# A change to a kernel

A Trainium2 kernel in raw Bass. Each change is traced through the code before it is run; then its result is given, and at the end why.

## The inputs

From the reference program:

~~~python
D_MODEL = 1024
BATCH = 1
SEQ = 512
DEPTH = 2
DEC_BATCH = 8
DEC_SEQ = 1
PAST_LEN = 256
PAGE_SIZE = 128
GROUP_W = D_MODEL // 4
HEAD_DIM = 64
N_HEADS_A = GROUP_W // HEAD_DIM
N_KV_HEADS = N_HEADS_A
N_IDX_HEADS = 8
IDX_DIM = 32
TOPK_MAX = 256
Q_BLOCK = 128
ROPE_THETA = 500000.0
B_W = GROUP_W
B_CONV = 3
C_W = GROUP_W
C_CONV = 31
D_HEAD_DIM = 64
D_HEADS = GROUP_W // D_HEAD_DIM
D_W = D_HEADS * D_HEAD_DIM
D_GROUPS = 2
D_STATE = 128
D_CONV = 4
D_XBC = D_W + 2 * D_GROUPS * D_STATE
SSD_CHUNK = 128
A_W = N_HEADS_A * HEAD_DIM
KV_W = N_KV_HEADS * HEAD_DIM
MIX_W = A_W + B_W + C_W + D_W
IN_SIZES = (A_W, KV_W, KV_W, N_IDX_HEADS * IDX_DIM, IDX_DIM, N_IDX_HEADS, B_W, B_W, B_W, 2 * C_W, D_W, D_XBC, D_HEADS)
IN_W = sum(IN_SIZES)
D_FF = -(-8 * D_MODEL // (3 * 256)) * 256
RMS_EPS = 1e-6
LN_EPS = 1e-5
kernel_name = 'hybrid_dsa_conv_ssd_decoder_step'
~~~

The reference program's inputs, by name, type and shape:

~~~text
x_prompt: float32 [1, 512, 1024]
x_sample: float32 [8, 1, 1024]
cache_k: float32 [2, 20, 128, 4, 64]
cache_v: float32 [2, 20, 128, 4, 64]
cache_kidx: float32 [2, 20, 128, 32]
page_table: int32 [8, 2]
state_bconv: float32 [2, 8, 2, 256]
state_cconv: float32 [2, 8, 30, 256]
state_dconv: float32 [2, 8, 3, 768]
state_ssm: float32 [2, 8, 4, 64, 128]
w_in: float32 [2, 1024, 3372]
w_out: float32 [2, 1024, 1024]
g_pre_mix: float32 [2, 1024]
g_post_mix: float32 [2, 1024]
g_pre_ffn: float32 [2, 1024]
g_post_ffn: float32 [2, 1024]
bconv_w: float32 [2, 3, 256]
cconv_w: float32 [2, 31, 256]
cconv_b: float32 [2, 256]
cln_g: float32 [2, 256]
cln_b: float32 [2, 256]
dconv_w: float32 [2, 4, 768]
dconv_b: float32 [2, 768]
dt_bias: float32 [2, 4]
a_log: float32 [2, 4]
d_skip: float32 [2, 4]
d_norm: float32 [2, 256]
ffn_gate: float32 [2, 1024, 2816]
ffn_up: float32 [2, 1024, 2816]
ffn_down: float32 [2, 2816, 1024]
~~~

## The kernel

This version passes the check below. Parts that the changes do not touch are left out, as marked.

~~~python
from contextlib import ExitStack
import numpy as np
import concourse.bass as bass
from concourse import mybir
F32 = mybir.dt.float32
I32 = mybir.dt.int32
ALU = mybir.AluOpType
ACT = mybir.ActivationFunctionType
AX = mybir.AxisListType
P = 128
D_MODEL, SEQ, DEPTH, NS, PAST, PAGE = 1024, 512, 2, 8, 256, 128
HEADS, HD, IH, ID = 4, 64, 8, 32
TOPK_PROMPT, TOPK_SAMPLE = 128, 64
THETA = 500000.0
B_CONV, C_CONV, D_CONV = 3, 31, 4
D_FF = 2816
N_STATE = 128
W = 256
T = SEQ + NS
HALF = T // 2
KC = D_MODEL // P
FFC = D_FF // P
QT = SEQ // P
TOK_W = 4 * W + ID + IH
FEAT0 = TOK_W
DT0 = FEAT0 + 9 * W
RMS_EPS, LN_EPS = 1e-6, 1e-5
MASKED = -1e30
TAKEN = -3e38
SLOTS = 4
SLAB = KC * W
ROWS_A = [("g_pre_mix", 8), ("g_post_mix", 8), ("g_pre_ffn", 8), ("g_post_ffn", 8), ("bconv_w", 6),
          ("cconv_w", 62), ("cconv_b", 2), ("cln_g", 2), ("cln_b", 2), ("d_norm", 2)]
ROWS_B = [("dconv_w", 24), ("dconv_b", 6)]
AT = {}
for _rows, _base in ((ROWS_A, 0), (ROWS_B, sum(n for _, n in ROWS_A))):
    for _name, _n in _rows:
        AT[_name] = _base
        _base += _n
NA_ROWS, NB_ROWS = sum(n for _, n in ROWS_A), sum(n for _, n in ROWS_B)
CONST = {}
# ... lines 42 to 49 left out
N_CONST = _at
def shape_constants():
    c = np.zeros((P, N_CONST), np.float32)
    def put(name, v):
        a, n = CONST[name]
        c[:, a:a + n] = np.asarray(v, np.float32).reshape(P, n)
# ... lines 56 to 65 left out
        half = rot // 2
# ... lines 67 to 73 left out
    a, _ = CONST["eps"]
    c[:, a], c[:, a + 1] = RMS_EPS, LN_EPS
    return c
def hybrid_decoder(nc, d, out):
# ... lines 78 to 80 left out
    def sb(name, shape, dt=F32):
        return ctx.enter_context(nc.sbuf_tensor(name, shape, dt))
    sems = []
    def sem(name):
        sems.append(ctx.enter_context(nc.semaphore(name)))
        return sems[-1]
    with ctx:
        cst = sb("cst", [P, N_CONST])
        x = sb("x", [P, KC, T])
        u = sb("u", [P, KC, T])
        ring = sb("ring", [P, SLOTS, SLAB])
        hid = sb("hid", [P, FFC * T])
        par = sb("par", [P, NA_ROWS + NB_ROWS])
        small = sb("small", [P, 64])
        pages = sb("pages", [1, 2 * NS], I32)
        tok8 = sb("tok8", [NS, TOK_W])
        ya = sb("ya", [P, 2, T])
        ctx_b = sb("ctx_b", [P, 2, NS, B_CONV])
        ctx_c = sb("ctx_c", [P, 2, NS, C_CONV])
        ctx_d = sb("ctx_d", [P, 6, NS, D_CONV])
# ... lines 101 to 103 left out
        arena = sb("arena", [P, 11424])
        side = sb("side", [P, 7200])
        PS = ctx.enter_context(nc.psum_tensor("PS", [P, 8, 512], F32))
        def view(t, at, *dims):
            n = int(np.prod(dims))
            v = t[:, at:at + n]
            names = "abcd"[:len(dims)]
            if len(dims) == 1:
                return v
            return v.rearrange(f"p ({' '.join(names)}) -> p {' '.join(names)}",
                               **{k: m for k, m in zip(names[:-1], dims[:-1])})
        def const(name):
            a, n = CONST[name]
            return cst[:, a:a + n]
        def pcol(name, i):
            return par[:, AT[name] + i:AT[name] + i + 1]
        ident, ones = const("ident"), const("ones")
        feat = view(hid, 0, 18, T)
        BX, GB, GC, GA, GG, ZG, XBC = 0, 2, 4, 6, 8, 10, 12
# ... lines 123 to 132 left out
        prob_t = view(arena, 9888, 2, SEQ)
        rope_a, rope_b = view(arena, 10912, 256), view(arena, 11168, 256)
        squares = view(arena, 3744, KC, T)
        rows_a, rows_b = view(arena, 7904, P), view(arena, 8032, P)
        rows_cc, rows_cb, rows_cd = view(arena, 8160, 2, W), view(arena, 8672, W), view(arena, 8928, 3 * W)
        h_t = view(arena, 2048, HEADS, HD)
        read_c = view(arena, 0, HEADS, SEQ)
# ... lines 140 to 166 left out
        pool_tmp = [arena[:, 10912:11424], sb("pool_tmp", [P, SEQ])[:, :]]
# ... lines 168 to 179 left out
        def pair(i):
            return PS[:, 2 * i:2 * i + 2, 0:HALF]
        def bank(i):
            return PS[:, i, :]
        def halves(ap):
            return ap.rearrange("p (h n) -> p h n", h=2)
        def row(t, l):
            return t[bass.ds(l, 1)]
        const_in, rows_in, sample_in = sem("const_in"), sem("rows_in"), sem("sample_in")
        x_turned, x_copied, x8_turned = sem("x_turned"), sem("x_copied"), sem("x8_turned")
        x_rows = view(arena, 0, QT, D_MODEL)
        x8 = side[0:NS, 0:D_MODEL]
        with nc.Block() as block:
            @block.sync
            def _(sp):
                sp.dma_start(cst[:, :], d["constants"]).then_inc(const_in, 16)
                for t in range(QT):
                    sp.dma_start(x_rows[:, t, :], d["x_prompt"][0, t * P:(t + 1) * P, :]).then_inc(rows_in, 16)
                sp.dma_start(x8, d["x_sample"].rearrange("b s f -> (b s) f")).then_inc(sample_in, 16)
                sp.dma_start(pages[:, :], d["page_table"].rearrange("(o b) g -> o (b g)", o=1)).then_inc(sample_in, 16)
                sp.wait_ge(sample_in, 32)
            @block.tensor
            def _(pe):
                pe.wait_ge(const_in, 16)
                pe.wait_ge(rows_in, 16 * QT)
                for c in range(KC):
                    for t in range(QT):
                        last = pe.transpose(bank(c)[:, t * P:(t + 1) * P], x_rows[:, t, c * P:(c + 1) * P], ident)
                    last.then_inc(x_turned, 1)
                pe.wait_ge(sample_in, 32)
                pe.wait_ge(x_copied, 1)
                for c in range(KC):
                    last = pe.transpose(bank(0)[:, c * NS:(c + 1) * NS], x8[:, c * P:(c + 1) * P], ident[0:NS, 0:NS])
                last.then_inc(x8_turned, 1)
            @block.vector
            def _(dve):
                for c in range(KC):
                    dve.wait_ge(x_turned, c + 1)
                    dve.tensor_copy(x[:, c, 0:SEQ], bank(c)).then_inc(x_copied, 1)
                dve.wait_ge(x8_turned, 1)
                dve.tensor_copy(x[:, :, SEQ:T], view(PS[:, 0, :], 0, KC, NS)).then_inc(x_copied, 1)
                dve.wait_ge(x_copied, KC + 1)
        nc.all_engine_barrier()
        kv_stored, stored, state_copied = sem("kv_stored"), sem("stored"), sem("state_copied")
        tails_stored, ssm_in = sem("tails_stored"), sem("ssm_in")
        N_KV, N_STATES, N_TAILS, N_SSM = 6, 3, 6, 2
        first_layer_sem = len(sems)
        params_in, scalars_in, states_in = sem("params_in"), sem("scalars_in"), sem("states_in")
        k_cache_in, v_cache_in, ki_cache_in = sem("k_cache_in"), sem("v_cache_in"), sem("ki_cache_in")
        slab_in = [sem(f"slab_in{i}") for i in range(SLOTS)]
        params_turned, params_ready = sem("params_turned"), sem("params_ready")
        states_turned, states_ready = sem("states_turned"), sem("states_ready")
        squares_ready, sums_ready, root_ready = sem("squares_ready"), sem("sums_ready"), sem("root_ready")
        normed, x_updated = sem("normed"), sem("x_updated")
# ... lines 234 to 244 left out
        vec, pool_step, conv_c_done, conv_c_started = sem("vec"), sem("pool_step"), sem("conv_c_done"), sem("conv_c_started")
# ... lines 246 to 262 left out
        FEAT_SLABS = [6, 7, 8, "dt", 4, 5, 3, 2, 0, 1]
        N_TOK, N_FEAT = 5, len(FEAT_SLABS)
# ... lines 265 to 267 left out
        GU_TURNS, DN_TURNS = 5, 4
# ... lines 269 to 272 left out
        FEAT_AT = {(s, c): i for i, (n, s, c) in enumerate(feat_tiles)}
        def feat_count(*chunks):
            return 1 + max(FEAT_AT[(c // 2, c % 2)] for c in chunks)
        DT_COUNT = 1 + FEAT_AT[("dt", None)]
        STEPS = [(blk, h) for blk in range(QT) for h in range(HEADS)]
        IDX = [(blk, h) for blk in range(1, QT) for h in range(IH)]
        with nc.Fori(0, DEPTH) as layer:
            with nc.Block() as block:
                @block.sync
                def _(sp):
                    l = layer
                    def used_up(n):
                        if n < N_TOK:
                            return tok_summed, (QT + 1) * (n + 1)
                        if n < OUT0:
                            return feat_summed, sum(1 for m, _, _ in feat_tiles if m <= n - N_TOK)
                        if n < GU0:
                            return out_summed, 2 * (n - OUT0 + 1)
                        return up_summed, 2 * ((n - GU0) // 2 + 1)
                    def slab(n, dst_w, src):
                        if n >= SLOTS:
                            sp.wait_ge(*used_up(n - SLOTS))
                        sp.dma_start(view(ring[:, n % SLOTS, :], 0, KC, W)[:, :, 0:dst_w], src)\
                          .then_inc(slab_in[n % SLOTS], 16)
                    def cols(name, a, w):
                        return row(d[name], l).rearrange("o (k p) n -> p (o k) n", p=P)[:, :, a:a + w]
                    for rows, tile in ((ROWS_A, rows_a), (ROWS_B, rows_b)):
                        at = 0
                        for name, n in rows:
                            src = row(d[name], l)
                            src = src.rearrange("o (c p) -> (o c) p", p=P) if src.ndim == 2 else \
                                src.rearrange("o t (c p) -> (o t c) p", p=P)
                            sp.dma_start(tile[at:at + n, :], src).then_inc(params_in, 16)
                            at += n
                    for n in range(2):
                        slab(n, W, cols("w_in", n * W, W))
                    per = 4 * (C_CONV - 1)
                    for half in range(2):
                        sp.dma_start(rows_cc[0:per, half, :], row(d["state_cconv"], l)[:, 4 * half:4 * half + 4]
                                     .rearrange("o b t c -> (o b t) c")).then_inc(states_in, 16)
                    sp.dma_start(rows_cb[0:2 * NS, :], row(d["state_bconv"], l)
                                 .rearrange("o b t c -> (o b t) c")).then_inc(states_in, 16)
# ... lines 315 to 336 left out
                    def ring_slot(n0, j):
                        return (n0 + j) % SLOTS
                    def gate_up(j, col):
                        src = row(d["ffn_up" if j % 2 else "ffn_gate"], l)\
                            .rearrange("o (k p) n -> p (o k) n", p=P)[:, :, bass.ds(col, W)]
                        slot = ring_slot(GU0, j)
                        sp.dma_start(view(ring[:, slot, :], 0, KC, W), src).then_inc(slab_in[slot], 16)
# ... lines 344 to 353 left out
                    def down(j, col):
                        src = row(d["ffn_down"], l).rearrange("o (k p) n -> p (o k) n", p=P)[
                            :, (j % 2) * 11:(j % 2) * 11 + 11, bass.ds(col, P)]
                        slot = ring_slot(DN0, j)
                        sp.dma_start(view(ring[:, slot, :], 0, 11, P), src).then_inc(slab_in[slot], 16)
# ... lines 359 to 366 left out
                def _(pe):
                    def slab_here(n):
                        pe.wait_ge(slab_in[n % SLOTS], 16 * (n // SLOTS + 1))
                        return view(ring[:, n % SLOTS, :], 0, KC, W)
                    pe.wait_ge(params_in, 16 * (len(ROWS_A) + len(ROWS_B)))
                    pe.transpose(bank(7)[:, 0:NA_ROWS], rows_a[0:NA_ROWS, :], ident[0:NA_ROWS, 0:NA_ROWS])
                    pe.transpose(bank(7)[:, NA_ROWS:NA_ROWS + NB_ROWS], rows_b[0:NB_ROWS, :],
                                 ident[0:NB_ROWS, 0:NB_ROWS]).then_inc(params_turned, 1)
                    def sum_squares(to, ready, first, each):
                        for k in range(KC):
                            pe.wait_ge(ready, first + each * (k + 1))
                            for h in range(2):
                                last = pe.matmul(to[:, h, :], ones, squares[:, k, h * HALF:(h + 1) * HALF],
                                                 start=(k == 0), stop=(k == KC - 1))
                        last.then_inc(sums_ready, 1)
                    sum_squares(pair(0), squares_ready, 0, 1)
                    pe.wait_ge(states_in, 64)
                    per = 4 * (C_CONV - 1)
                    for c in range(2):
                        for half in range(2):
                            at = (2 * c + half) * per
                            pe.transpose(bank(6)[:, at:at + per], rows_cc[0:per, half, c * P:(c + 1) * P],
                                         ident[0:per, 0:per])
                        pe.transpose(bank(5)[:, c * 16:(c + 1) * 16], rows_cb[0:16, c * P:(c + 1) * P], ident[0:16, 0:16])
                    for c in range(6):
                        last = pe.transpose(bank(5)[:, 32 + c * 24:32 + (c + 1) * 24], rows_cd[0:24, c * P:(c + 1) * P],
                                            ident[0:24, 0:24])
                    last.then_inc(states_turned, 1)
                    g = 0
                    pe.wait_ge(states_ready, 3)
                    pe.wait_ge(params_ready, 1)
                    for s in range(N_TOK):
                        w = W if s < 4 else ID + IH
                        wt = slab_here(s)
                        for t in range(QT + 1):
                            m = P if t < QT else NS
                            to = bank(2 + g % 6)[0:m, 0:w]
# ... lines 404 to 409 left out
                            last.then_inc(tok_summed, 1)
                            g += 1
                    pe.wait_ge(tok_ready, g)
                    for j, (src, c, need) in enumerate(((tok_q, 0, 1), (tok_q, 1, 1), (tok_k, 0, 2), (tok_k, 1, 2),
                                                        (tok_qi, 0, 3), (tok_qi, 1, 3), (ki_four, 0, 4))):
                        pe.wait_ge(rope_done, need)
                        if j == 0:
                            pe.wait_ge(root_ready, 1)
                        flat = src.rearrange("p t a b -> p t (a b)") if src.ndim == 4 else src
                        for t in range(QT):
# ... lines 420 to 435 left out
                    def spread(b):
                        if b >= 2:
                            pe.wait_ge(rows_used, b - 1)
                        pick = ident[0:NS, b:b + 1].broadcast_to([NS, P])
                        pe.matmul(bank(4 + 2 * (b % 2))[:, 0:W], pick, tok8[:, 0:W], start=True, stop=True)
                        pe.matmul(bank(5 + 2 * (b % 2))[:, 0:TOK_W - 3 * W], pick, tok8[:, 3 * W:TOK_W],
                                  start=True, stop=True).then_inc(rows_spread, 1)
# ... lines 443 to 595 left out
                        last = pe.transpose(to, feat[:, XBC + c, T - 11:T], ident)
                    last.then_inc(tails_turned, 1)
                    pe.wait_ge(cln_dve, 1)
                    pe.wait_ge(conv_c_done, 1)
                    pe.wait_ge(tails_ready, 4)
                    for c in range(2):
                        for h in range(2):
# ... lines 603 to 675 left out
                    def root_of(n, sums, scale, eps):
                        act.wait_ge(sums_ready, n + 1)
                        act.activation(halves(root[:, :]), sums, ACT.Sqrt, bias=const("eps")[:, eps:eps + 1], scale=scale)\
                           .then_inc(root_ready, 1)
# ... lines 680 to 697 left out
                    def feature_out(upto):
                        while feat_i[0] < upto:
                            i = feat_i[0]
                            n, s, c = feat_tiles[i]
                            act.wait_ge(feat_summed, i + 1)
                            if s == "dt":
                                act.copy(halves(temp[0:HEADS, 3, :]), pair(i % 2)[0:HEADS]).then_inc(feat_ready, 1)
                            else:
                                func = {GG // 2: ACT.Sigmoid, ZG // 2: ACT.Silu}.get(s, ACT.Copy)
                                act.activation(halves(feat[:, 2 * s + c, :]), pair(i % 2), func).then_inc(feat_ready, 1)
                            feat_i[0] += 1
# ... lines 709 to 816 left out
                def _(dve):
                    made = [0]
                    def step(ins):
                        ins.then_inc(vec, 1)
                        made[0] += 1
                    def settle():
                        dve.wait_ge(vec, made[0])
                    def normalise(n, source, gain, to):
                        dve.wait_ge(root_ready, n + 1)
                        step(dve.reciprocal(rstd[:, :], root[:, :]))
                        settle()
                        for k in range(KC):
                            dve.scalar_tensor_tensor(to[:, k, :], source[:, k, :], pcol(gain, k), rstd[:, :], ALU.mult, ALU.mult)\
                               .then_inc(normed, 1)
                    dve.wait_ge(params_turned, 1)
                    dve.tensor_copy(par[:, :], bank(7)[:, 0:NA_ROWS + NB_ROWS]).then_inc(params_ready, 1)
                    dve.wait_ge(params_ready, 1)
                    normalise(0, x, "g_pre_mix", u)
                    dve.wait_ge(states_turned, 1)
                    dve.tensor_copy(ctx_c[:, :, :, 0:C_CONV - 1].rearrange("p c b t -> p (c b) t"),
                                    view(PS[:, 6, :], 0, 2 * NS, C_CONV - 1)).then_inc(states_ready, 1)
                    dve.tensor_copy(ctx_b[:, :, :, 0:2].rearrange("p c b t -> p (c b) t"),
                                    view(PS[:, 5, :], 0, 2 * NS, 2)).then_inc(states_ready, 1)
                    dve.tensor_copy(ctx_d[:, :, :, 0:3].rearrange("p c b t -> p (c b) t"),
                                    view(PS[:, 5, :], 32, 6 * NS, 3)).then_inc(states_ready, 1)
                    def rope(v, heads, rot, tables, p, blocks):
                        half = rot // 2
                        n = blocks * heads
                        a = rope_a[0:p, 0:n * rot].rearrange("p (t h r) -> p t h r", h=heads, r=rot)
                        b = rope_b[0:p, 0:n * rot].rearrange("p (t h r) -> p t h r", h=heads, r=rot)
                        tabs = [const(x)[0:p].rearrange("p (t r) -> p t r", t=blocks).unsqueeze(2) for x in tables]
                        full, part = [p, blocks, heads, rot], [p, blocks, heads, half]
                        for t in range(blocks):
                            step(dve.tensor_tensor(a[:, t], v[:, t], tabs[0][:, t].broadcast_to([p, heads, rot]), ALU.mult))
                            step(dve.tensor_tensor(b[:, t, :, 0:half], v[:, t, :, half:rot],
                                                   tabs[1][:, t].broadcast_to([p, heads, half]), ALU.mult))
                            step(dve.tensor_tensor(b[:, t, :, half:rot], v[:, t, :, 0:half],
                                                   tabs[2][:, t].broadcast_to([p, heads, half]), ALU.mult))
                        settle()
                        for t in range(blocks):
                            last = dve.tensor_tensor(v[:, t], a[:, t], b[:, t], ALU.add)
                            if t < blocks - 1:
                                step(last)
                        return last
                    tab, tab_i = ("cos", "nsin", "sin"), ("cos_i", "nsin_i", "sin_i")
                    for s, (t, heads, width, rot, tb) in ((0, (tok_q, HEADS, HD, 16, tab)), (1, (tok_k, HEADS, HD, 16, tab)),
                                                          (3, (tok_qi, IH, ID, 8, tab_i)), (4, (kiw, 1, ID, 8, tab_i))):
                        dve.wait_ge(tok_ready, 5 * s + 4)
                        v = t[:, :, 0:heads * width].rearrange("p t (h c) -> p t h c", c=width)[:, :, :, 0:rot]
                        ins = rope(v, heads, rot, tb, P, QT)
                        if s < 4:
                            ins.then_inc(rope_done, 1)
                            dve.wait_ge(rope_done, 1 + (0, 1, None, 2)[s])
                        else:
                            step(ins)
# ... lines 872 to 978 left out
                    def conv(to, source, name, chunk, taps, bias, chunks):
                        w = lambda tap: pcol(name, tap * chunks + chunk)
                        if bias is None:
                            step(dve.tensor_scalar(to[:, 0:SEQ], source[:, 0:SEQ], w(taps - 1), None, ALU.mult))
                        else:
                            step(dve.tensor_scalar(to[:, 0:SEQ], source[:, 0:SEQ], w(taps - 1), bias, ALU.mult, ALU.add))
                        for back in range(1, taps):
                            settle()
                            step(dve.scalar_tensor_tensor(to[:, back:SEQ], source[:, 0:SEQ - back], w(taps - 1 - back),
                                                          to[:, back:SEQ], ALU.mult, ALU.add))
                    def conv8(to, window, name, taps, chunks, scratch, bias):
                        w = par[:, AT[name]:AT[name] + taps * chunks].rearrange("p (t c) -> p c t", c=chunks)
                        pr = scratch[:, 0:chunks * NS * taps].rearrange("p (c b t) -> p c b t", b=NS, t=taps)
                        for c in range(chunks):
                            step(dve.tensor_tensor(pr[:, c], window[:, c], w[:, c].unsqueeze(1).broadcast_to([P, NS, taps]), ALU.mult))
                        settle()
                        for c in range(chunks):
                            step(dve.tensor_reduce(to[:, c, SEQ:T], pr[:, c], AX.X, ALU.add))
                        settle()
                        if bias is not None:
                            for c in range(chunks):
                                step(dve.tensor_scalar(to[:, c, SEQ:T], to[:, c, SEQ:T], pcol(bias, c), None, ALU.add))
                            settle()
# ... lines 1002 to 1063 left out
                        cols = slice(c * P, (c + 1) * P)
                        step(dve.tensor_tensor_scan(csdt[0:HEADS, cols], ones[0:HEADS, :], e[:, cols], 0.0, ALU.mult, ALU.add))
                    dve.tensor_copy(csdt[0:HEADS, SEQ:T], e[:, SEQ:T]).then_inc(dt_dve, 1)
                    for j in range(len(STEPS) + 1):
                        if j < len(STEPS):
                            blk, h = STEPS[j]
                            keys = (blk + 1) * P
# ... lines 1071 to 1076 left out
                            settle()
                            dve.tensor_scalar(neg_max[:, j % 2:j % 2 + 1], top_max[:, j % 2:j % 2 + 1], -HD ** -0.5, None,
                                              ALU.mult).then_inc(logits_masked, 1)
                        if j >= 1:
                            i = j - 1
                            blk, h = STEPS[i]
                            keys = (blk + 1) * P
# ... lines 1084 to 1086 left out
                            settle()
                            dve.tensor_scalar(rect[:, i % 2, 0:keys], rect[:, i % 2, 0:keys], rden[:, b2], None, ALU.mult)\
                               .then_inc(prob_ready, 1)
                    dve.wait_ge(dt_pe, 1)
                    cs_dt = view(PS[:, 6, :], 0, QT, 64)
                    cs4, dt4, we4 = (t.rearrange("p (c h) -> p c h", h=HEADS) for t in (cst_tok, dt_tok, w_end))
                    step(dve.tensor_copy(cs4, cs_dt[:, :, 0:HEADS]))
# ... lines 1094 to 1198 left out
                    def add_normed(n, gain):
                        dve.wait_ge(root_ready, n + 1)
                        step(dve.reciprocal(rstd[:, :], root[:, :]))
                        settle()
                        for k in range(KC):
                            step(dve.scalar_tensor_tensor(u[:, k, :], u[:, k, :], pcol(gain, k), rstd[:, :], ALU.mult, ALU.mult))
                            settle()
                            dve.tensor_tensor(x[:, k, :], x[:, k, :], u[:, k, :], ALU.add).then_inc(x_updated, 1)
                    add_normed(1, "g_post_mix")
                    dve.sem_inc(hidden_ready, 2)
                    normalise(2, x, "g_pre_ffn", u)
                    dve.wait_ge(stored, layer * (16 * N_SSM) + 16 * N_SSM)
                    with dve.Fori(0, FFC // 2) as i:
                        for c in range(2):
                            dve.wait_ge(gate_ready, i * 2 + (c + 1))
# ... lines 1214 to 1219 left out
                def _(pool):
                    l = layer
                    def tokens(t):
                        return row(t, l)[0:1, 0].rearrange("o (t p) h c -> p (o t) (h c)", p=P) if t.ndim == 5 else \
                            row(t, l)[0:1, 0].rearrange("o (t p) c -> p (o t) c", p=P)
                    pool.dma_start(ssm, row(d["state_ssm"], l).rearrange("o b (c h) p n -> (h p) (o b c) n", c=2))\
                        .then_inc(ssm_in, 16)
                    pool.wait_ge(rope_done, 2)
                    pool.dma_start(tokens(k_prompt), tok_k).then_inc(kv_stored, 16)
                    pool.wait_ge(tok_ready, 14)
                    pool.dma_start(tokens(v_prompt), tok_v).then_inc(kv_stored, 16)
                    pool.wait_ge(rope_done, 5)
                    pool.dma_start(tokens(kidx_prompt), kiw[:, :, 0:ID]).then_inc(kv_stored, 16)
                    for t, at in ((k_sample, W), (v_sample, 2 * W)):
                        pool.dma_start(row(t, l).rearrange("o b s h c -> (o b s) (h c)"), tok8[:, at:at + W]).then_inc(kv_stored, 16)
                    pool.dma_start(row(kidx_sample, l).rearrange("o b s c -> (o b s) c"), tok8[:, 4 * W:4 * W + ID])\
                        .then_inc(kv_stored, 16)
                    for t, name in ((bconv_sample, "state_bconv"), (cconv_sample, "state_cconv"), (dconv_sample, "state_dconv")):
                        n = t.shape[2]
                        pool.dma_start(row(t, l)[:, :, 0:n - 1].rearrange("o b t c -> (o b) t c"),
                                       row(d[name], l)[:, :, 1:n].rearrange("o b t c -> (o b) t c")).then_inc(state_copied, 16)
                    pool.wait_ge(gate_in, 2)
                    pool.wait_ge(cln_dve, 1)
                    made = 0
                    w = lambda tap, c: pcol("cconv_w", 2 * tap + c)
                    for c in range(2):
                        pool.tensor_scalar(feat[:, GG + c, 0:SEQ], feat[:, GA + c, 0:SEQ], w(C_CONV - 1, c), pcol("cconv_b", c),
                                           ALU.mult, ALU.add).then_inc(pool_step, 1)
                        made += 1
                    for back in range(1, C_CONV):
                        for c in range(2):
                            pool.tensor_scalar(pool_tmp[c][:, back:SEQ], feat[:, GA + c, 0:SEQ - back], w(C_CONV - 1 - back, c),
                                               None, ALU.mult).then_inc(pool_step, 1)
                            made += 1
                        pool.wait_ge(pool_step, made)
                        for c in range(2):
                            acc = feat[:, GG + c, back:SEQ]
                            pool.tensor_tensor(acc, acc, pool_tmp[c][:, back:SEQ], ALU.add).then_inc(pool_step, 1)
                            made += 1
                        pool.wait_ge(pool_step, made)
                    pool.sem_inc(conv_c_done, 1)
                    pool.wait_ge(tails_ready, 4)
                    for src, lo, t_p, t_s in ((tail_b, 2, bconv_prompt, bconv_sample), (tail_c, 30, cconv_prompt, cconv_sample),
                                              (tail_d, 3, dconv_prompt, dconv_sample)):
                        pool.dma_start(row(t_p, l).rearrange("o b t c -> (o b t) c"), src[0:lo, :]).then_inc(tails_stored, 16)
                        pool.dma_start(row(t_s, l)[:, :, lo - 1].rearrange("o b c -> (o b) c"), src[lo:lo + NS, :])\
                            .then_inc(tails_stored, 16)
                    pool.wait_ge(state_dve, QT + 1)
                    pool.dma_start(row(ssm_prompt, l)[0:1, 0].rearrange("o (c h) p n -> (h p) (o c) n", c=2), ssm_rows)\
                        .then_inc(stored, 16)
                    pool.wait_ge(ssm_done, 1)
                    pool.dma_start(row(ssm_sample, l).rearrange("o b (c h) p n -> (h p) (o b c) n", c=2), ssm).then_inc(stored, 16)
                    pool.wait_ge(kv_stored, layer * (16 * N_KV) + 16 * N_KV)
                    pool.wait_ge(state_copied, layer * (16 * N_STATES) + 16 * N_STATES)
                    pool.wait_ge(tails_stored, layer * (16 * N_TAILS) + 16 * N_TAILS)
                    pool.wait_ge(stored, layer * (16 * N_SSM) + 16 * N_SSM)
# ... lines 1276 to 1282 left out
            def _(pe):
                for t in range(QT + 1):
                    m = P if t < QT else NS
                    for q in range(2):
                        n = 2 * t + q
                        if n >= 8:
                            pe.wait_ge(y_copied, n - 7)
                        for c in range(4):
                            last = pe.transpose(bank(n % 8)[0:m, c * P:(c + 1) * P], x[:, 4 * q + c, t * P:t * P + m], ident)
                        last.then_inc(y_turned, 1)
            @block.vector
            def _(dve):
                for t in range(QT + 1):
                    m = P if t < QT else NS
                    for q in range(2):
                        dve.wait_ge(y_turned, 2 * t + q + 1)
                        dve.tensor_copy(y_rows[0:m, t, 512 * q:512 * (q + 1)], bank((2 * t + q) % 8)[0:m, :]).then_inc(y_copied, 1)
            @block.sync
            def _(sp):
                for t in range(QT + 1):
                    sp.wait_ge(y_copied, 2 * t + 2)
                    to = y_prompt[0, t * P:(t + 1) * P, :] if t < QT else y_sample.rearrange("b s f -> (b s) f")
                    sp.dma_start(to, y_rows[0:P if t < QT else NS, t, :]).then_inc(y_stored, 16)
                sp.wait_ge(y_stored, 16 * (QT + 1))
    return nc
_INS = ["x_prompt", "x_sample", "cache_k", "cache_v", "cache_kidx", "page_table", "state_bconv", "state_cconv",
# ... lines 1309 to 1311 left out
_XBC = W + 4 * N_STATE
_OUTS = [(1, SEQ, D_MODEL), (NS, 1, D_MODEL), (DEPTH, 1, SEQ, HEADS, HD), (DEPTH, 1, SEQ, HEADS, HD),
# ... lines 1314 to 1316 left out
def kernel(**inputs):
# ... lines 1318 to 1321 left out
    for name in _INS:
        a = np.ascontiguousarray(inputs[name])
        arrays[f"in_{name}"] = a
        dram[name] = nc.dram_tensor(f"in_{name}", a.shape, mybir.dt.from_np(a.dtype), kind="ExternalInput").ap()
    arrays["constants"] = shape_constants()
    dram["constants"] = nc.dram_tensor("constants", arrays["constants"].shape, F32, kind="ExternalInput").ap()
    outs = [nc.dram_tensor(f"out_{i}", shape, F32, kind="ExternalOutput").ap() for i, shape in enumerate(_OUTS)]
# ... lines 1329 to 1332 left out
~~~

## The check

Each version is built for the chip and then run in the instruction-level simulator with its race detector on. The run must end, and the outputs must be finite and agree with the reference within bounds. A version can fail by a data race, a semaphore race, a deadlock, NaN or inf, wrong values, a read of memory that it has not written, or a refusal by the build. The simulator fills memory that was never written with NaN and refuses most reads of bytes that still belong to an earlier tile.

## Change 1, to the kernel above

~~~diff
--- before.py
+++ after.py
@@ -90,7 +90,8 @@
         u = sb("u", [P, KC, T])
         ring = sb("ring", [P, SLOTS, SLAB])
         hid = sb("hid", [P, FFC * T])
-        par = sb("par", [P, NA_ROWS + NB_ROWS])
+        all_par = sb("all_par", [P, DEPTH, NA_ROWS + NB_ROWS])
+        par = sb("par", [P, 1, NA_ROWS + NB_ROWS])
         small = sb("small", [P, 64])
         pages = sb("pages", [1, 2 * NS], I32)
         tok8 = sb("tok8", [NS, TOK_W])
@@ -116,7 +117,7 @@
             a, n = CONST[name]
             return cst[:, a:a + n]
         def pcol(name, i):
-            return par[:, AT[name] + i:AT[name] + i + 1]
+            return par[:, 0, AT[name] + i:AT[name] + i + 1]
         ident, ones = const("ident"), const("ones")
         feat = view(hid, 0, 18, T)
         BX, GB, GC, GA, GG, ZG, XBC = 0, 2, 4, 6, 8, 10, 12
@@ -133,7 +134,7 @@
         prob_t = view(arena, 9888, 2, SEQ)
         rope_a, rope_b = view(arena, 10912, 256), view(arena, 11168, 256)
         squares = view(arena, 3744, KC, T)
-        rows_a, rows_b = view(arena, 7904, P), view(arena, 8032, P)
+        rows_of = [[view(arena, 4096 + (2 * l + q) * P, P) for q in range(2)] for l in range(DEPTH)]
         rows_cc, rows_cb, rows_cd = view(arena, 8160, 2, W), view(arena, 8672, W), view(arena, 8928, 3 * W)
         h_t = view(arena, 2048, HEADS, HD)
         read_c = view(arena, 0, HEADS, SEQ)
@@ -186,6 +187,7 @@
         def row(t, l):
             return t[bass.ds(l, 1)]
         const_in, rows_in, sample_in = sem("const_in"), sem("rows_in"), sem("sample_in")
+        params_in, params_turned = sem("params_in"), sem("params_turned")
         x_turned, x_copied, x8_turned = sem("x_turned"), sem("x_copied"), sem("x8_turned")
         x_rows = view(arena, 0, QT, D_MODEL)
         x8 = side[0:NS, 0:D_MODEL]
@@ -197,6 +199,15 @@
                     sp.dma_start(x_rows[:, t, :], d["x_prompt"][0, t * P:(t + 1) * P, :]).then_inc(rows_in, 16)
                 sp.dma_start(x8, d["x_sample"].rearrange("b s f -> (b s) f")).then_inc(sample_in, 16)
                 sp.dma_start(pages[:, :], d["page_table"].rearrange("(o b) g -> o (b g)", o=1)).then_inc(sample_in, 16)
+                for l in range(DEPTH):
+                    for rows, tile in zip((ROWS_A, ROWS_B), rows_of[l]):
+                        at = 0
+                        for name, n in rows:
+                            src = d[name][l:l + 1]
+                            src = src.rearrange("o (c p) -> (o c) p", p=P) if src.ndim == 2 else \
+                                src.rearrange("o t (c p) -> (o t c) p", p=P)
+                            sp.dma_start(tile[at:at + n, :], src).then_inc(params_in, 16)
+                            at += n
                 sp.wait_ge(sample_in, 32)
             @block.tensor
             def _(pe):
@@ -211,6 +222,12 @@
                 for c in range(KC):
                     last = pe.transpose(bank(0)[:, c * NS:(c + 1) * NS], x8[:, c * P:(c + 1) * P], ident[0:NS, 0:NS])
                 last.then_inc(x8_turned, 1)
+                pe.wait_ge(params_in, 16 * DEPTH * (len(ROWS_A) + len(ROWS_B)))
+                pe.wait_ge(x_copied, DEPTH + 1)
+                for l in range(DEPTH):
+                    pe.transpose(bank(1 + l)[:, 0:NA_ROWS], rows_of[l][0][0:NA_ROWS, :], ident[0:NA_ROWS, 0:NA_ROWS])
+                    pe.transpose(bank(1 + l)[:, NA_ROWS:NA_ROWS + NB_ROWS], rows_of[l][1][0:NB_ROWS, :],
+                                 ident[0:NB_ROWS, 0:NB_ROWS]).then_inc(params_turned, 1)
             @block.vector
             def _(dve):
                 for c in range(KC):
@@ -218,16 +235,19 @@
                     dve.tensor_copy(x[:, c, 0:SEQ], bank(c)).then_inc(x_copied, 1)
                 dve.wait_ge(x8_turned, 1)
                 dve.tensor_copy(x[:, :, SEQ:T], view(PS[:, 0, :], 0, KC, NS)).then_inc(x_copied, 1)
-                dve.wait_ge(x_copied, KC + 1)
+                for l in range(DEPTH):
+                    dve.wait_ge(params_turned, l + 1)
+                    dve.tensor_copy(all_par[:, l, :], bank(1 + l)[:, 0:NA_ROWS + NB_ROWS]).then_inc(x_copied, 1)
+                dve.wait_ge(x_copied, KC + 1 + DEPTH)
         nc.all_engine_barrier()
         kv_stored, stored, state_copied = sem("kv_stored"), sem("stored"), sem("state_copied")
         tails_stored, ssm_in = sem("tails_stored"), sem("ssm_in")
         N_KV, N_STATES, N_TAILS, N_SSM = 6, 3, 6, 2
         first_layer_sem = len(sems)
-        params_in, scalars_in, states_in = sem("params_in"), sem("scalars_in"), sem("states_in")
+        scalars_in, states_in = sem("scalars_in"), sem("states_in")
         k_cache_in, v_cache_in, ki_cache_in = sem("k_cache_in"), sem("v_cache_in"), sem("ki_cache_in")
         slab_in = [sem(f"slab_in{i}") for i in range(SLOTS)]
-        params_turned, params_ready = sem("params_turned"), sem("params_ready")
+        params_ready = sem("params_ready")
         states_turned, states_ready = sem("states_turned"), sem("states_ready")
         squares_ready, sums_ready, root_ready = sem("squares_ready"), sem("sums_ready"), sem("root_ready")
         normed, x_updated = sem("normed"), sem("x_updated")
@@ -296,14 +316,6 @@
                           .then_inc(slab_in[n % SLOTS], 16)
                     def cols(name, a, w):
                         return row(d[name], l).rearrange("o (k p) n -> p (o k) n", p=P)[:, :, a:a + w]
-                    for rows, tile in ((ROWS_A, rows_a), (ROWS_B, rows_b)):
-                        at = 0
-                        for name, n in rows:
-                            src = row(d[name], l)
-                            src = src.rearrange("o (c p) -> (o c) p", p=P) if src.ndim == 2 else \
-                                src.rearrange("o t (c p) -> (o t c) p", p=P)
-                            sp.dma_start(tile[at:at + n, :], src).then_inc(params_in, 16)
-                            at += n
                     for n in range(2):
                         slab(n, W, cols("w_in", n * W, W))
                     per = 4 * (C_CONV - 1)
@@ -368,10 +380,6 @@
                     def slab_here(n):
                         pe.wait_ge(slab_in[n % SLOTS], 16 * (n // SLOTS + 1))
                         return view(ring[:, n % SLOTS, :], 0, KC, W)
-                    pe.wait_ge(params_in, 16 * (len(ROWS_A) + len(ROWS_B)))
-                    pe.transpose(bank(7)[:, 0:NA_ROWS], rows_a[0:NA_ROWS, :], ident[0:NA_ROWS, 0:NA_ROWS])
-                    pe.transpose(bank(7)[:, NA_ROWS:NA_ROWS + NB_ROWS], rows_b[0:NB_ROWS, :],
-                                 ident[0:NB_ROWS, 0:NB_ROWS]).then_inc(params_turned, 1)
                     def sum_squares(to, ready, first, each):
                         for k in range(KC):
                             pe.wait_ge(ready, first + each * (k + 1))
@@ -380,23 +388,23 @@
                                                  start=(k == 0), stop=(k == KC - 1))
                         last.then_inc(sums_ready, 1)
                     sum_squares(pair(0), squares_ready, 0, 1)
-                    pe.wait_ge(states_in, 64)
-                    per = 4 * (C_CONV - 1)
-                    for c in range(2):
-                        for half in range(2):
-                            at = (2 * c + half) * per
-                            pe.transpose(bank(6)[:, at:at + per], rows_cc[0:per, half, c * P:(c + 1) * P],
-                                         ident[0:per, 0:per])
-                        pe.transpose(bank(5)[:, c * 16:(c + 1) * 16], rows_cb[0:16, c * P:(c + 1) * P], ident[0:16, 0:16])
-                    for c in range(6):
-                        last = pe.transpose(bank(5)[:, 32 + c * 24:32 + (c + 1) * 24], rows_cd[0:24, c * P:(c + 1) * P],
-                                            ident[0:24, 0:24])
-                    last.then_inc(states_turned, 1)
                     g = 0
-                    pe.wait_ge(states_ready, 3)
-                    pe.wait_ge(params_ready, 1)
                     for s in range(N_TOK):
                         w = W if s < 4 else ID + IH
+                        if s == 2:
+                            pe.wait_ge(root_ready, 1)
+                        pe.wait_ge(states_in, 64)
+                        per = 4 * (C_CONV - 1)
+                        for c in range(2):
+                            for half in range(2):
+                                at = (2 * c + half) * per
+                                pe.transpose(bank(0)[:, at:at + per], rows_cc[0:per, half, c * P:(c + 1) * P],
+                                             ident[0:per, 0:per])
+                            pe.transpose(bank(1)[:, c * 16:(c + 1) * 16], rows_cb[0:16, c * P:(c + 1) * P], ident[0:16, 0:16])
+                        for c in range(6):
+                            last = pe.transpose(bank(1)[:, 32 + c * 24:32 + (c + 1) * 24], rows_cd[0:24, c * P:(c + 1) * P],
+                                                ident[0:24, 0:24])
+                        last.then_inc(states_turned, 1)
                         wt = slab_here(s)
                         for t in range(QT + 1):
                             m = P if t < QT else NS
@@ -410,6 +418,7 @@
                             last.then_inc(tok_summed, 1)
                             g += 1
                     pe.wait_ge(tok_ready, g)
+                    pe.wait_ge(states_ready, 3)
                     for j, (src, c, need) in enumerate(((tok_q, 0, 1), (tok_q, 1, 1), (tok_k, 0, 2), (tok_k, 1, 2),
                                                         (tok_qi, 0, 3), (tok_qi, 1, 3), (ki_four, 0, 4))):
                         pe.wait_ge(rope_done, need)
@@ -596,7 +605,7 @@
                         last = pe.transpose(to, feat[:, XBC + c, T - 11:T], ident)
                     last.then_inc(tails_turned, 1)
                     pe.wait_ge(cln_dve, 1)
-                    pe.wait_ge(conv_c_done, 1)
+                    pe.wait_ge(conv_c_done, 2)
                     pe.wait_ge(tails_ready, 4)
                     for c in range(2):
                         for h in range(2):
@@ -828,17 +837,9 @@
                         for k in range(KC):
                             dve.scalar_tensor_tensor(to[:, k, :], source[:, k, :], pcol(gain, k), rstd[:, :], ALU.mult, ALU.mult)\
                                .then_inc(normed, 1)
-                    dve.wait_ge(params_turned, 1)
-                    dve.tensor_copy(par[:, :], bank(7)[:, 0:NA_ROWS + NB_ROWS]).then_inc(params_ready, 1)
+                    dve.tensor_copy(par[:, :, :], all_par[:, bass.ds(layer, 1), :]).then_inc(params_ready, 1)
                     dve.wait_ge(params_ready, 1)
                     normalise(0, x, "g_pre_mix", u)
-                    dve.wait_ge(states_turned, 1)
-                    dve.tensor_copy(ctx_c[:, :, :, 0:C_CONV - 1].rearrange("p c b t -> p (c b) t"),
-                                    view(PS[:, 6, :], 0, 2 * NS, C_CONV - 1)).then_inc(states_ready, 1)
-                    dve.tensor_copy(ctx_b[:, :, :, 0:2].rearrange("p c b t -> p (c b) t"),
-                                    view(PS[:, 5, :], 0, 2 * NS, 2)).then_inc(states_ready, 1)
-                    dve.tensor_copy(ctx_d[:, :, :, 0:3].rearrange("p c b t -> p (c b) t"),
-                                    view(PS[:, 5, :], 32, 6 * NS, 3)).then_inc(states_ready, 1)
                     def rope(v, heads, rot, tables, p, blocks):
                         half = rot // 2
                         n = blocks * heads
@@ -858,9 +859,19 @@
                             if t < blocks - 1:
                                 step(last)
                         return last
+                    def take_states():
+                        dve.wait_ge(states_turned, 1)
+                        dve.tensor_copy(ctx_c[:, :, :, 0:C_CONV - 1].rearrange("p c b t -> p (c b) t"),
+                                        view(PS[:, 0, :], 0, 2 * NS, C_CONV - 1)).then_inc(states_ready, 1)
+                        dve.tensor_copy(ctx_b[:, :, :, 0:2].rearrange("p c b t -> p (c b) t"),
+                                        view(PS[:, 1, :], 0, 2 * NS, 2)).then_inc(states_ready, 1)
+                        dve.tensor_copy(ctx_d[:, :, :, 0:3].rearrange("p c b t -> p (c b) t"),
+                                        view(PS[:, 1, :], 32, 6 * NS, 3)).then_inc(states_ready, 1)
                     tab, tab_i = ("cos", "nsin", "sin"), ("cos_i", "nsin_i", "sin_i")
                     for s, (t, heads, width, rot, tb) in ((0, (tok_q, HEADS, HD, 16, tab)), (1, (tok_k, HEADS, HD, 16, tab)),
                                                           (3, (tok_qi, IH, ID, 8, tab_i)), (4, (kiw, 1, ID, 8, tab_i))):
+                        if s == 3:
+                            take_states()
                         dve.wait_ge(tok_ready, 5 * s + 4)
                         v = t[:, :, 0:heads * width].rearrange("p t (h c) -> p t h c", c=width)[:, :, :, 0:rot]
                         ins = rope(v, heads, rot, tb, P, QT)
@@ -987,7 +998,7 @@
                             step(dve.scalar_tensor_tensor(to[:, back:SEQ], source[:, 0:SEQ - back], w(taps - 1 - back),
                                                           to[:, back:SEQ], ALU.mult, ALU.add))
                     def conv8(to, window, name, taps, chunks, scratch, bias):
-                        w = par[:, AT[name]:AT[name] + taps * chunks].rearrange("p (t c) -> p c t", c=chunks)
+                        w = par[:, 0, AT[name]:AT[name] + taps * chunks].rearrange("p (t c) -> p c t", c=chunks)
                         pr = scratch[:, 0:chunks * NS * taps].rearrange("p (c b t) -> p c b t", b=NS, t=taps)
                         for c in range(chunks):
                             step(dve.tensor_tensor(pr[:, c], window[:, c], w[:, c].unsqueeze(1).broadcast_to([P, NS, taps]), ALU.mult))
@@ -1064,6 +1075,16 @@
                         cols = slice(c * P, (c + 1) * P)
                         step(dve.tensor_tensor_scan(csdt[0:HEADS, cols], ones[0:HEADS, :], e[:, cols], 0.0, ALU.mult, ALU.add))
                     dve.tensor_copy(csdt[0:HEADS, SEQ:T], e[:, SEQ:T]).then_inc(dt_dve, 1)
+                    taps_left = list(range(C_CONV))
+                    def conv_c_tap():
+                        back = taps_left.pop(0)
+                        w = pcol("cconv_w", 2 * (C_CONV - 1 - back))
+                        acc = feat[:, GG, back:SEQ]
+                        if back:
+                            settle()
+                            step(dve.scalar_tensor_tensor(acc, feat[:, GA, 0:SEQ - back], w, acc, ALU.mult, ALU.add))
+                        else:
+                            step(dve.tensor_scalar(acc, feat[:, GA, 0:SEQ], w, pcol("cconv_b", 0), ALU.mult, ALU.add))
                     for j in range(len(STEPS) + 1):
                         if j < len(STEPS):
                             blk, h = STEPS[j]
@@ -1077,6 +1098,8 @@
                             settle()
                             dve.tensor_scalar(neg_max[:, j % 2:j % 2 + 1], top_max[:, j % 2:j % 2 + 1], -HD ** -0.5, None,
                                               ALU.mult).then_inc(logits_masked, 1)
+                        for _ in range(min(2, len(taps_left))):
+                            conv_c_tap()
                         if j >= 1:
                             i = j - 1
                             blk, h = STEPS[i]
@@ -1087,6 +1110,8 @@
                             settle()
                             dve.tensor_scalar(rect[:, i % 2, 0:keys], rect[:, i % 2, 0:keys], rden[:, b2], None, ALU.mult)\
                                .then_inc(prob_ready, 1)
+                    settle()
+                    dve.sem_inc(conv_c_done, 1)
                     dve.wait_ge(dt_pe, 1)
                     cs_dt = view(PS[:, 6, :], 0, QT, 64)
                     cs4, dt4, we4 = (t.rearrange("p (c h) -> p c h", h=HEADS) for t in (cst_tok, dt_tok, w_end))
@@ -1205,9 +1230,9 @@
                             settle()
                             dve.tensor_tensor(x[:, k, :], x[:, k, :], u[:, k, :], ALU.add).then_inc(x_updated, 1)
                     add_normed(1, "g_post_mix")
+                    dve.wait_ge(stored, layer * (16 * N_SSM) + 16 * N_SSM)
                     dve.sem_inc(hidden_ready, 2)
                     normalise(2, x, "g_pre_ffn", u)
-                    dve.wait_ge(stored, layer * (16 * N_SSM) + 16 * N_SSM)
                     with dve.Fori(0, FFC // 2) as i:
                         for c in range(2):
                             dve.wait_ge(gate_ready, i * 2 + (c + 1))
@@ -1240,23 +1265,20 @@
                                        row(d[name], l)[:, :, 1:n].rearrange("o b t c -> (o b) t c")).then_inc(state_copied, 16)
                     pool.wait_ge(gate_in, 2)
                     pool.wait_ge(cln_dve, 1)
-                    made = 0
-                    w = lambda tap, c: pcol("cconv_w", 2 * tap + c)
-                    for c in range(2):
-                        pool.tensor_scalar(feat[:, GG + c, 0:SEQ], feat[:, GA + c, 0:SEQ], w(C_CONV - 1, c), pcol("cconv_b", c),
-                                           ALU.mult, ALU.add).then_inc(pool_step, 1)
+                    made, c = 1, 1
+                    w = lambda tap: pcol("cconv_w", 2 * tap + c)
+                    pool.tensor_scalar(feat[:, GG + c, 0:SEQ], feat[:, GA + c, 0:SEQ], w(C_CONV - 1), pcol("cconv_b", c),
+                                       ALU.mult, ALU.add).then_inc(pool_step, 1)
+                    for back in range(1, C_CONV):
+                        tap = pool_tmp[back % 2][:, back:SEQ]
+                        pool.tensor_scalar(tap, feat[:, GA + c, 0:SEQ - back], w(C_CONV - 1 - back),
+                                           None, ALU.mult).then_inc(pool_step, 1)
                         made += 1
-                    for back in range(1, C_CONV):
-                        for c in range(2):
-                            pool.tensor_scalar(pool_tmp[c][:, back:SEQ], feat[:, GA + c, 0:SEQ - back], w(C_CONV - 1 - back, c),
-                                               None, ALU.mult).then_inc(pool_step, 1)
-                            made += 1
                         pool.wait_ge(pool_step, made)
-                        for c in range(2):
-                            acc = feat[:, GG + c, back:SEQ]
-                            pool.tensor_tensor(acc, acc, pool_tmp[c][:, back:SEQ], ALU.add).then_inc(pool_step, 1)
-                            made += 1
-                        pool.wait_ge(pool_step, made)
+                        acc = feat[:, GG + c, back:SEQ]
+                        pool.tensor_tensor(acc, acc, tap, ALU.add).then_inc(pool_step, 1)
+                        made += 1
+                    pool.wait_ge(pool_step, made)
                     pool.sem_inc(conv_c_done, 1)
                     pool.wait_ge(tails_ready, 4)
                     for src, lo, t_p, t_s in ((tail_b, 2, bconv_prompt, bconv_sample), (tail_c, 30, cconv_prompt, cconv_sample),
~~~

### Trace

1. The hunks, in order.
 - `all_par` [P, 2, 118] is new, and `par` becomes [P, 1, 118].
 - `pcol` gains index 0.
 - `rows_a`/`rows_b` become `rows_of`, at arena 4096 to 4607.
 - `params_in` and `params_turned` move before the loop.
 - SP loads the rows of both layers in the first block. PE turns them into banks 1 and 2. DVE copies them to `all_par`, and the last wait becomes KC + 1 + DEPTH.
 - The layer's parameter loads, its bank 7 transposes and the PE wait on `params_ready` go.
 - The state transposes move from banks 5/6 to banks 0/1 and into `for s in range(N_TOK)`. `states_ready` is waited for after that loop.
 - `conv_c_done` must now reach 2.
 - DVE fills `par` from `all_par`. `take_states()` runs at s == 3.
 - `conv8` indexes `par[:, 0, ...]`.
 - DVE performs conv C for chunk 0 between attention steps, and Pool performs chunk 1.
 - The DVE wait on `stored` moves before `sem_inc(hidden_ready, 2)`.

2. First-block parameters. ROWS_A has 10 entries and ROWS_B has 2, so PE waits for `params_in` 16*2*12 = 384, which is exactly the full total. Row counts are 108 + 30 = 138, not 118: 8*4 + 6 + 62 + 2*4 = 108, and 24 + 6 = 30. The correct `all_par` shape is therefore [P, 2, 138], 1104 bytes per partition, the only real growth. A bank holds 512 fp32, so 138 columns fit. `x_rows` occupies arena 0 to 4095 and `rows_of` starts at 4096: they are disjoint. 108 rows fit in 128 partitions.

3. Do the transposes into banks 1 and 2 overtake the copies of x? `pe.wait_ge(x_copied, DEPTH + 1)` waits for 3, and DVE increments in the order c = 0, 1, 2, so banks 0, 1 and 2 have been read. `x8` uses bank 0 only. DVE waits for `params_turned` 1, then 2, and copies banks 1 and 2. Final count: 8 + 1 + 2 = 11, equal to KC + 1 + DEPTH. The barrier follows, so squares at arena 3744 upward cannot meet the PE reads of `rows_of`. This part is ordered.

4. `par` in the layer. `dve.tensor_copy(par[:, :, :], all_par[:, bass.ds(layer, 1), :])` has matching [P, 1, 138] sides in SBUF. DVE waits for `params_ready` 1 before `normalise`. `params_in` and `params_turned` now lie before `first_layer_sem`, and nothing in the printed layer waits on them. PE never reads `par` in the printed lines, so losing its wait there removes no visible order. Pool reads `par` only after `cln_dve`, which DVE increments later.

5. The moved state transposes, by indentation. Only `pe.wait_ge(root_ready, 1)` stands under `if s == 2:`. `pe.wait_ge(states_in, 64)`, the four bank 0 transposes, the bank 1 transposes and `last.then_inc(states_turned, 1)` stand at the level of the loop body. They therefore run for s = 0, 1, 2, 3, 4.

6. Trip s = 0. What comes just before on PE is `sum_squares(pair(0), squares_ready, 0, 1)`, whose last matmul raises `sums_ready` to 1. `pair(0)` is banks 0 and 1, columns 0 to 259. ACT then runs `act.wait_ge(sums_ready, n + 1)` and `act.activation(halves(root[:, :]), sums, ACT.Sqrt, ...)`, which for n = 0 must read those sums from the pair; its call line is left out, but `root_ready` 1 gates `normalise(0, ...)` and these are the only sums yet. PE meanwhile needs only `states_in` 64 and writes bank 0 columns 0 to 479 (per = 120; at = 0, 120, 240, 360) and bank 1 columns 0 to 175. Those columns overlap the sums in both banks.

7. Is there an order from the ACT read to those writes? `states_in` comes from SP loads: two for `rows_cc`, one for `rows_cb`, and the remaining load in left-out lines. The printed SP lines before them issue slabs 0 and 1, both below SLOTS, without any wait on ACT. The wait on `root_ready` comes only at s == 2. `slab_here(0)` and any wait in the left-out matmul lines on `normed` come after the s = 0 transposes in PE's queue. Nothing printed orders the ACT read before the PE write. The Trainium skill's PSUM page says that two engines on one bank and quadrant at once raise `PSUM_COLLISION` with wrong data, and that the hardware does not arbitrate. The transposes would also replace sums that the root still needs.

8. A second look at the same place, on the DVE side. `take_states()` waits for `states_turned` 1, which trip s = 0 already satisfies. DVE reaches it after rope on q and k, having waited for `tok_ready` 5*1 + 4 = 9. Nothing in that wait holds back the PE transposes of s = 2 (tokens summed so far: 10), s = 3 or s = 4, which rewrite banks 0 and 1. The wait on `states_ready` 3 is placed after the whole loop. The DVE reads of `view(PS[:, 0, :], ...)` and the later trips' PE writes are therefore unordered too. Even where the rewritten values are identical, the accesses still conflict.

9. Does the loop block? `states_in` stays at 64, so every trip passes. `root_ready` 1 depends on `sums_ready`, already issued. `states_turned` reaches 5 while the wait asks for 1; all its increments come from PE in order, and MATMULs complete in program order. `states_ready` reaches 3. No cycle appears.

10. Conv C. Pool for c = 1: `pool_step` is 1 after the first op, the first tap raises it to 2 and is waited for, and the add gives 3. The next tap uses the other buffer and waits for 4, covering the previous add. At back = 30 the count ends at 61 and is waited for. DVE takes 31 taps, two per step over 17 steps, finishing in trip 15 with one tap; `settle()` comes before each accumulation and before `sem_inc(conv_c_done, 1)`. The two increments meet the wait for 2 in either order. Chunks 0 and 1 are disjoint in `feat`. Whether DVE has seen GA ready rests on left-out lines.

11. The `stored` wait moved earlier: Pool's stores follow `tails_ready`, `state_dve` and `ssm_done`, none of which visibly needs `hidden_ready`. No printed cycle results.

12. Weighing. The parameter move closes on the printed lines, and so does the conv split, except for GA, which rests on left-out lines. The state transposes do not: at s = 0 PE writes banks 0 and 1 with no order against ACT's read of the first sums, and later trips conflict with DVE's reads. The race detector should meet the first of these in layer 0, ahead of any comparison of values. The forecast is a data race in PSUM banks 0/1.

Verdict before the run: it fails with a data race (chance of passing: 3 in 100).

### Result

The version failed with a data race.

~~~text
PsumBankConflict: PSUM bank conflict (core 0): PE WRITE(PS) and the earlier Activation READ(PS) both use PSUM bank 0, partitions 0-31, and nothing orders them: the earlier instruction is Activation instruction #9 and engine PE is only synchronized with Activation instructions through #8.
Prior Instruction I-2546 : ACT Activation wait:S[sums_ready]>=1 out=[dt.float32@root_set:[[520, 128], [1, 520]]] in=[dt.float32@PS_set:[[4096, 128], [512, 2], [1, 260]], dt.float32@cst_set+764:[[1054, 128], [1, 1]], 0.0009765625, 0] func=ActivationFunctionType.Sqrt  update:S[root_ready]++1
Current Instruction I-872 :  PE Matmult wait:S[states_in]>=64 out=[dt.float32@PS_set:[[4096, 128], [1, 120]]] in=[dt.float32@cst_set:[[1054, 120], [1, 120]], dt.float32@arena_set+8160:[[11424, 120], [1, 128]]] start_tensor_calc=True stop_tensor_calc=True is_transpose=True tile_size=(128, 128) tile_position=(0, 0) 
~~~

## Trying a fix

Steps 5 to 7 found this fault. I-872 is the s = 0 transpose, held only by `states_in` 64; I-2546 is the Sqrt reading `PS`, which raises `root_ready`. The block belongs under `if s == 2:`, behind that wait, which also cures step 8's repeated writes.

~~~diff
--- before.py
+++ after.py
@@ -394,16 +394,16 @@
                         if s == 2:
                             pe.wait_ge(root_ready, 1)
-                        pe.wait_ge(states_in, 64)
-                        per = 4 * (C_CONV - 1)
-                        for c in range(2):
-                            for half in range(2):
-                                at = (2 * c + half) * per
-                                pe.transpose(bank(0)[:, at:at + per], rows_cc[0:per, half, c * P:(c + 1) * P],
-                                             ident[0:per, 0:per])
-                            pe.transpose(bank(1)[:, c * 16:(c + 1) * 16], rows_cb[0:16, c * P:(c + 1) * P], ident[0:16, 0:16])
-                        for c in range(6):
-                            last = pe.transpose(bank(1)[:, 32 + c * 24:32 + (c + 1) * 24], rows_cd[0:24, c * P:(c + 1) * P],
-                                                ident[0:24, 0:24])
-                        last.then_inc(states_turned, 1)
+                            pe.wait_ge(states_in, 64)
+                            per = 4 * (C_CONV - 1)
+                            for c in range(2):
+                                for half in range(2):
+                                    at = (2 * c + half) * per
+                                    pe.transpose(bank(0)[:, at:at + per], rows_cc[0:per, half, c * P:(c + 1) * P],
+                                                 ident[0:per, 0:per])
+                                pe.transpose(bank(1)[:, c * 16:(c + 1) * 16], rows_cb[0:16, c * P:(c + 1) * P], ident[0:16, 0:16])
+                            for c in range(6):
+                                last = pe.transpose(bank(1)[:, 32 + c * 24:32 + (c + 1) * 24], rows_cd[0:24, c * P:(c + 1) * P],
+                                                    ident[0:24, 0:24])
+                            last.then_inc(states_turned, 1)
                         wt = slab_here(s)
                         for t in range(QT + 1):
~~~

The block now runs once, after `root_ready` 1, so the Sqrt has read banks 0 and 1. `states_turned` reaches 1, DVE copies at s == 3, and PE waits for `states_ready` 3 after the loop; the token tiles use banks 2 to 7. No cycle shows. The remaining risk is hidden: left-out views that might overlap the `rows_cc` range in the arena, and left-out lines that order GA and GG for the DVE taps. A pass is likely. Chance of passing: 86 in 100.

The patched version passed the check.

The run confirms the patch on the simulator; the patched version was not run on a chip. It cures the fault: the transposes now follow `root_ready` 1, which ACT's read itself raises. It gives up no part of the change. The forecast named possible hidden faults in left-out lines, on the `rows_cc` range and on GA and GG; the check met none.

## Why change 1 failed

The deciding rule is on the Trainium skill's PSUM page: two engines must not overlap on one bank and 32-partition quadrant, whatever columns they touch. Before the change the state transposes went to banks 5 and 6, not to the pair that the root reads, so they needed no wait on ACT. A chip is exposed as well, and an early transpose also replaces the sums (not run).

The trace in hindsight. Steps 5 to 7 decided it: indentation, then the first trip, then the missing order against ACT. Step 1 is false in both widths, "`all_par` [P, 2, 118]" and "`par` becomes [P, 1, 118]"; 108 + 30 = 138, as step 2 corrects. Recounted and right: 384, 3, 11, columns 0 to 479 and 0 to 175, `pool_step` 61, 31 taps ending in trip 15. Step 8's second conflict, DVE reads against later transposes, was never reported by a run; the patched version lacks it, since it transposes once per layer. Steps 6, 7, 8 and 10 rested partly on left-out lines; the message settles step 6's ACT call. The patched version settles the doubts about GA, `conv_c_done` and the moved `stored` wait as far as the simulator goes.

To carry over. When PE work is moved into a loop and onto PSUM banks another engine still reads, check by indentation on which trips it runs, and that some wait, direct or through another engine, orders the reader's access before PE's first write there.
